# A change to a kernel

A Trainium2 kernel in raw Bass. Each change is traced through the code before it is run; then its result is given, and at the end why.

## The inputs

From the reference program:

~~~python
D_MODEL = 1024
BATCH = 1
SEQ = 256
DEPTH = 2
HEAD_DIM = 64
CONV_CH = 256
CONV_K = 31
SC_CH = 256
SC_K = 3
SWA_Q_HEADS = 4
SWA_KV_HEADS = 2
WINDOW = 128
BLOCK = 128
FOX_HEADS = 4
N_BUCKETS = 32
MAX_DISTANCE = 128
D_FF = 2816
N_BRANCH = 4
EPS = 1e-6
NEG_INF = -1e30
SWA_COLS = (SWA_Q_HEADS + 2 * SWA_KV_HEADS) * HEAD_DIM
FOX_COLS = 3 * FOX_HEADS * HEAD_DIM + FOX_HEADS
_SIZES = (CONV_CH, CONV_CH,
          SC_CH, SC_CH, SC_CH,
          SWA_Q_HEADS * HEAD_DIM, SWA_KV_HEADS * HEAD_DIM, SWA_KV_HEADS * HEAD_DIM,
          FOX_HEADS * HEAD_DIM, FOX_HEADS * HEAD_DIM, FOX_HEADS * HEAD_DIM, FOX_HEADS,
          N_BRANCH * D_MODEL)
SPLITS = tuple(int(s) for s in np.cumsum(_SIZES)[:-1])
IN_COLS = int(sum(_SIZES))
DEPTH_2 = 4
N_MIXERS = 3
MEM_LEN = 256
DA_HEADS = 8
DA_QK_DIM = 64
DA_V_DIM = 2 * DA_QK_DIM
Q_BLOCK = 128
REL_BUCKETS = 32
REL_MAX_DIST = 128
HG_EXPAND = 128
HG_HEADS = D_MODEL // HG_EXPAND
HG_V_DIM = D_MODEL // HG_HEADS
def setup_inputs(seed=0):
    out = dict(first_inputs(seed))
    for name, value in second_inputs(seed + 1).items():
        if name != "x":
            out[name + "_2"] = value
    return out
def setup_inputs(seed=0):
    import zlib
    import numpy as np
    out = dict(_drawn_inputs(seed))
    spreads = {}
    factors = {'conf_ln_b': 3.394,
     'swa_q_norm': 5.982,
     'swa_k_norm': 6.171,
     'swa_sink': 3.17,
     'fox_q_norm': 4.54,
     'fox_k_norm': 4.076,
     'norm_cross_2': 8.0,
     'norm_ffn_2': 3.164,
     'norm_mem_2': 8.0,
     'norm_final_2': 2.804,
     'da_lk1_2': 4.837,
     'da_lk2_2': 8.0,
     'da_subln_2': 4.53,
     'hg_lower_bounds_2': 6.729,
     'hg_onorm_2': 7.809,
     'sg_vnorm_2': 8.0}
    for name, (base, spread) in spreads.items():
        noise = np.random.default_rng([zlib.crc32(name.encode()), seed]).standard_normal(out[name].shape)
        drawn = base * np.exp(spread * noise) if base else spread * noise
        out[name] = __import__('jax').numpy.asarray(drawn.astype(out[name].dtype))
    for name, factor in factors.items():
        out[name] = (out[name] * factor).astype(out[name].dtype)
    return out
~~~

## The kernel

This version passes the check below. Parts that the changes do not touch are left out, as marked.

~~~python
import math
import numpy as np
import concourse.bass as bass
from concourse import mybir
F32 = mybir.dt.float32
F32R = mybir.dt.float32r
I32 = mybir.dt.int32
ALU = mybir.AluOpType
ACT = mybir.ActivationFunctionType
AX = mybir.AxisListType
P = 128
T = 256
TB = T // P
D = 1024
KD = D // P
DFF = 2816
FP = DFF // 256
UW = 2048
RING = 4
LEAD = RING - 1
L1, L2 = 2, 4
HD = 64
CK, SK = 31, 3
NB = 32
PERIOD = 384
# ... lines 26 to 32 left out
UNITS = L1 * (2 * 3 * FP + 34) + sum({"diff": 16, "hgrn": 20, "sgu": 12}[m] + 16 + 3 * FP for m in MIXERS)
# ... lines 34 to 51 left out
PCOL, NPAR = param_columns()
CCOL = {"ident": (0, P), "causal": (P, T), "reset64": (P + T, T), "reset128": (P + 2 * T, T),
# ... lines 54 to 80 left out
    for n, last in enumerate((128, 256)):
# ... lines 82 to 84 left out
def build(nc, w_units, params_d, consts_d, hot_d, rel_d, x_d, mem_d, ws_d, bs_d, out_d,
          table_d, units=UNITS, stop_after=None):
# ... lines 87 to 93 left out
    raw = sb("raw", RING * UW)
    wh = sb("wh", RING * UW, F32R)
# ... lines 96 to 98 left out
    ah = sb("ah", KD * T, F32R)
    al = sb("al", KD * T, F32R)
    full = sb("full", KD * T)
    mh = sb("mh", KD * T, F32R)
    ml = sb("ml", KD * T, F32R)
    par = sb("par", NPAR)
    con = sb("con", NCONST)
    ones = sb("ones", T)
# ... lines 107 to 116 left out
    def w(name, first, width, dt=F32):
        assert first + width <= WORK
        return sb(name, width, dt, offset=work_at + 4 * first)
# ... lines 120 to 123 left out
    sp = w("sp", 1088, 2 * (SK - 1 + T))
# ... lines 125 to 128 left out
    cum = w("cum", 10824, 3 * T)
    sq1 = w("sq1", 11592, 512)
# ... lines 131 to 136 stand in the diff
    bias2 = w("bias2", 6144, 2048)
    prob2 = w("prob2", 8192, 2048)
# ... lines 139 to 142 left out
    hv = w("hv", 6144, 2048)
    hg = w("hg", 8192, 2048)
# ... lines 145 to 155 stand in the diff
    memx = w("memx", 8192, 2048)
    def chunks(t, n=KD):
        return t[:, 0:n * T].rearrange("p (c t) -> p c t", c=n)
    def pcol(name, c=0, width=1, rows=P):
        first, size = PCOL[name]
        assert c + width <= size
        return par[0:rows, first + c:first + c + width]
    def ccol(name):
        first, size = CCOL[name]
        return con[:, first:first + size]
    ident = ccol("ident")
    G = [nc.alloc_psum_tensor(f"G{i}", [P, 512], F32) for i in range(4)]
    S = [nc.alloc_psum_tensor(f"S{i}", [P, 1024], F32) for i in range(2)]
    sem = {}
    def semaphore(name):
        sem[name] = nc.alloc_semaphore(name)
        return sem[name]
    raw_landed = [semaphore(f"raw_landed{i}") for i in range(RING)]
# ... lines 174 to 180 stand in the diff
    ones_ready = semaphore("ones_ready")
    squares_ready = semaphore("squares_ready")
    sums_ready = semaphore("sums_ready")
    input_squared = semaphore("input_squared")
    added = semaphore("added")
# ... lines 186 to 191 left out
    acts_ready = semaphore("acts_ready")
# ... lines 193 to 196 left out
    x_ready = semaphore("x_ready")
# ... lines 198 to 211 left out
    pe_to_vec = semaphore("pe_to_vec")
    cum_copied = semaphore("cum_copied")
    vec_step = semaphore("vec_step")
    act_step = semaphore("act_step")
    table_out = semaphore("table_out")
    bias_in = semaphore("bias_in")
# ... lines 218 to 224 stand in the diff
        def __init__(self):
            self.taken, self.given, self.last = {}, {}, None
        def next(self, s, k=1):
            self.taken[s.name] = self.taken.get(s.name, 0) + k
            return self.taken[s.name]
        def one(self, s):
            self.given[s.name] = self.given.get(s.name, 0) + 1
            self.last = s
            return 1
        def sofar(self, s):
            return self.given[s.name]
        def latest(self):
            return self.last, self.given[self.last.name]
# ... lines 238 to 240 left out
    for i, kind in enumerate(MIXERS):
# ... lines 242 to 246 left out
    def segments(count, peel):
        loops = (count - peel) // RING
        return count - loops * RING, loops
# ... lines 250 to 254 left out
        return [dict(nk=T, turn=range(4), frees=exp_ready) for g in range(2)]
# ... lines 256 to 274 stand in the diff
                    sp.dma_start(raw[:, j * UW:(j + 1) * UW], w_units[i * RING + j, :, :])\
                        .then_inc(raw_landed[j], 16)
            for c2 in range(KD // 2):
                sp.wait_ge(result, c2 + 1)
# ... lines 279 to 285 stand in the diff
                pool.wait_ge(high_ready, n + 1)
                pool.tensor_tensor(wl[:, j * UW:(j + 1) * UW], raw[:, j * UW:(j + 1) * UW],
                                   wh[:, j * UW:(j + 1) * UW].bitcast(F32), ALU.subtract)\
# ... lines 289 to 293 left out
        def _(pe):
            c = Seen()
            unit = [0]
            gbank, sbank = [0], [0]
# ... lines 298 to 319 left out
            def features(out, j, xh, xl, fcs=2, col=256):
                for fc in range(fcs):
                    for k in range(KD):
                        parts = [(wcut(wh, j, k * 256 + fc * P, P), wcut(wl, j, k * 256 + fc * P, P),
# ... lines 324 to 340 stand in the diff
                    if k % 2 == 0:
                        pe.wait_ge(acts, c.next(acts))
                    for tb in range(TB):
# ... lines 344 to 348 left out
            def tokens(out, j, xh, xl, first=0, width=256, base=0):
                for tb in range(TB):
                    parts = [(xh[:, k * T + tb * P:k * T + tb * P + P], xl[:, k * T + tb * P:k * T + tb * P + P],
                              wcut(wh, j, k * 256 + first, width), wcut(wl, j, k * 256 + first, width))
# ... lines 353 to 366 stand in the diff
                        ins = tokens_by_input(out, j, xh, xl, first)
                    else:
                        ins = tokens(out, j, xh, xl)
                    ins.then_inc(unit_done, 1)
                    unit[0] += 1
# ... lines 372 to 379 left out
            def keep_warm(n):
                k = gbank[0]
                if k - len(G) in gfree:
                    pe.wait_ge(*gfree[k - len(G)])
                for _ in range(n):
                    pe.matmul(G[k % len(G)][:, 0:P], ones[:, 0:P], ones[:, 0:P], start=True, stop=True)
# ... lines 386 to 395 stand in the diff
                pe.wait_ge(squares_ready, c.next(squares_ready))
# ... lines 397 to 400 left out
            def ffn():
                n0 = unit[0]
                s0, v0 = expect.get("silu_ready", 0), expect.get("gated", 0)
                g0 = gbank[0]
                def unit_of(j, u, n, free):
# ... lines 406 to 412 left out
                    ins.then_inc(unit_done, 1)
                head, loops = segments(2 * FP, 4)
# ... lines 415 to 452 left out
                head, loops = segments(FP - 2, 1)
# ... lines 454 to 506 left out
            def head_norm(src, warm):
                out = s_bank(mean_used)
                for k in range(KD):
                    if k % 4 == 0:
                        pe.wait_ge(squares_ready, c.next(squares_ready))
                    ins = pe.matmul(out[0:KD, 0:T], pick[:, KD - 1 - k:2 * KD - 1 - k],
                                    src[:, k * T:(k + 1) * T], start=k == 0, stop=k == KD - 1)
                ins.then_inc(sums_ready, 1)
                keep_warm(warm)
                pe.wait_ge(vec_to_pe, c.next(vec_to_pe))
                for half in range(2):
                    out = s_bank(copied)
                    for k in range(4):
                        hot = ident[0:KD, 4 * half + k:4 * half + k + 1].to_broadcast([KD, P])
                        ins = pe.matmul(out[:, k * T:(k + 1) * T], hot, root[0:KD, 0:T], start=True, stop=True)
                    ins.then_inc(pe_to_vec, 1)
                keep_warm(WARM["head_norm"])
# ... lines 524 to 531 left out
            def mix1(l):
# ... lines 533 to 574 left out
                def score(g, out):
                    kind, qb = ("swa", g) if g < 2 else ("fox", g - 2)
# ... lines 577 to 593 left out
                def values(g, pt):
                    kind, qb = ("swa", g) if g < 2 else ("fox", g - 2)
# ... lines 596 to 631 left out
            def diff(i):
# ... lines 633 to 641 left out
                pe.matmul(out[:, 0:2], ones[0:HD, 0:P], small[0:HD, 16:18], start=True, stop=True)\
                    .then_inc(pe_to_vec, 1)
# ... lines 644 to 660 left out
                def between(g):
                    if g % 2 == 0 and g < 6:
                        projection(2, copied, ah, al)
# ... lines 664 to 670 stand in the diff
                projection(2, copied, ah, al)
                projection(4, act_out, ah, al)
                projection(4, copied, ah, al, kind="tokens")
# ... lines 674 to 680 left out
                ins.then_inc(pe_to_vec, 1)
                keep_warm(WARM["gating"])
                for _ in LEVELS:
                    pe.wait_ge(vec_to_pe, c.next(vec_to_pe))
                    for half in range(2):
# ... lines 686 to 690 left out
                        ins.then_inc(pe_to_vec, 1)
                    keep_warm(WARM["level"])
                pe.wait_ge(vec_to_pe, c.next(vec_to_pe))
                for half in range(2):
                    out = s_bank(copied)
                    for hh in range(4):
                        h = 4 * half + hh
                        for tb in range(2):
                            o = out[:, (2 * hh + tb) * P:(2 * hh + tb + 1) * P]
                            ins = pe.matmul(o, hv[:, tb * D + h * P:tb * D + (h + 1) * P],
                                            logf[:, (2 * h + tb) * P:(2 * h + tb + 1) * P],
                                            start=True, stop=tb == 0)
                            if tb == 1:
                                ins = pe.matmul(o, hv[:, h * P:(h + 1) * P], root[:, h * P:(h + 1) * P],
# ... lines 705 to 711 stand in the diff
                projection(2, act_out, ah, al, kind="tokens")
                projection(4, act_out, ah, al)
                keep_warm(WARM["gating"])
                pe.wait_ge(vec_to_pe, c.next(vec_to_pe))
                for n in range(2):
                    out = s_bank(copied)
                    for g in range(8):
                        ins = pe.matmul(out[:, g * P:(g + 1) * P], sv[:, n * D + g * P:n * D + (g + 1) * P],
# ... lines 720 to 726 stand in the diff
                projection(2, copied, mh, ml)
                projection(4, copied, mh, ml, kind="tokens")
                projection(4, copied, ah, al, acts_ready)
# ... lines 730 to 738 left out
                def values(g, pt):
                    for half in range(2):
                        out = g_bank(mixed_in)
                        for n in range(4):
                            f = 4 * half + n
                            ins = pv(out[:, n * P:(n + 1) * P],
# ... lines 745 to 751 stand in the diff
                                onehot[0:NB + 1, n * PERIOD:(n + 1) * PERIOD], start=True, stop=True)
            ins.then_inc(pe_to_vec, 1)
            gbank[0] = 2
# ... lines 755 to 766 left out
        def _(act):
            c = Seen()
# ... lines 769 to 774 stand in the diff
                return G[(gbank[0] - 1) % len(G)]
            def s_next():
                sbank[0] += 1
                return S[(sbank[0] - 1) % len(S)]
            def high(n, j, turn):
                act.wait_ge(raw_landed[j], 16 * turn + 16)
                if not isinstance(n, int) or n >= RING:
                    act.wait_ge(unit_done, n + (1 - RING))
                act.activation(wh[:, j * UW:(j + 1) * UW], raw[:, j * UW:(j + 1) * UW], ACT.Copy)\
                    .then_inc(high_ready, 1)
            def step(k=1):
                for _ in range(k):
                    n = unit[0] + LEAD
                    if early[0]:
                        early[0] = 0
                    elif n < units:
                        high(n, n % RING, n // RING)
                    unit[0] += 1
            def warm(func):
                act.wait_ge(*c.latest())
                act.activation(small[:, 90:91], small[:, 91:92], func).then_inc(act_step, c.one(act_step))
            def squares(src, updated=True):
                for k in range(KD // 2):
                    if updated:
                        act.wait_ge(x_ready, c.next(x_ready))
# ... lines 800 to 823 stand in the diff
                act.wait_ge(*c.latest())
                warm(ACT.Sqrt)
# ... lines 826 to 842 left out
            def cut(dst=ah, pairs=range(KD // 2), src=full):
                for k in pairs:
                    act.wait_ge(full_ready, c.next(full_ready))
                    act.activation(dst[:, k * 512:(k + 1) * 512], src[:, k * 512:(k + 1) * 512],
                                          ACT.Copy).then_inc(acts_high, c.one(acts_high))
# ... lines 848 to 857 left out
                        .then_inc(act_out, c.one(act_out))
# ... lines 859 to 869 stand in the diff
                def pair(u, p, n, turn_a, turn_b, wait):
# ... lines 871 to 882 left out
                with act.Fori(0, loops) as i:
                    for u in (head, head + 2):
                        n = n0 + u
# ... lines 886 to 897 stand in the diff
                if loops - last > 0:
                    with act.Fori(0, loops - last) as i:
                        for j in range(RING):
# ... lines 901 to 906 stand in the diff
                    act.wait_ge(max_ready, c.next(max_ready))
# ... lines 908 to 934 left out
            def mix1(l):
# ... lines 936 to 990 left out
                    branch_part(k)
# ... lines 992 to 998 stand in the diff
                    act.dma_start(memx[:, :], mem_d).then_inc(memory_in, 16)
# ... lines 1000 to 1014 left out
                for k in range(2):
                    act.activation(prob2[:, k * 1024:(k + 1) * 1024], full[:, k * 1024:(k + 1) * 1024],
# ... lines 1017 to 1034 stand in the diff
                act.wait_ge(vec_to_act, c.next(vec_to_act))
                act.activation(he[:, 0:32], he[:, 0:32], ACT.Exp).then_inc(act_to_vec, c.one(act_to_vec))
# ... lines 1037 to 1042 left out
                act.wait_ge(*c.latest())
                act.activation(he[:, :], he[:, :], ACT.Exp, scale=-1.0).then_inc(act_step, c.one(act_step))
                act.wait_ge(*c.latest())
# ... lines 1046 to 1049 left out
                act.wait_ge(*c.latest())
                act.activation(he[:, :], he[:, :], ACT.Exp, scale=-1.0).then_inc(act_step, c.one(act_step))
                act.wait_ge(*c.latest())
# ... lines 1053 to 1065 left out
                for k in range(2):
                    act.activation(he[:, k * 1024:(k + 1) * 1024], hq[:, k * 1024:(k + 1) * 1024],
# ... lines 1068 to 1076 stand in the diff
                act.dma_start(sbs[:, :], bs_d.to_broadcast([P, 1024])).then_inc(bias_in, 16)
                input_root()
                act.wait_ge(vec_to_act, c.next(vec_to_act))
                for u in range(4):
                    step()
                    act.wait_ge(unit_done, unit[0])
# ... lines 1083 to 1089 left out
                act.wait_ge(*c.latest())
# ... lines 1091 to 1093 left out
                ins.then_inc(act_step, c.one(act_step))
                act.wait_ge(*c.latest())
# ... lines 1096 to 1114 stand in the diff
            unit = [0]
            gbank, sbank = [2], [0]
# ... lines 1117 to 1119 left out
            def s_next():
                sbank[0] += 1
                return S[(sbank[0] - 1) % len(S)]
            def step(k=1):
                unit[0] += k
            def bc(ap, n):
                return ap.unsqueeze(2).to_broadcast([ap.shape[0], ap.shape[1], n])
            flag = small[:, 92:93]
            def low(k, src, dsth, dstl):
                dve.wait_ge(acts_high, c.next(acts_high))
                dve.tensor_tensor(dstl[:, k * 512:(k + 1) * 512], src[:, k * 512:(k + 1) * 512],
                                     dsth[:, k * 512:(k + 1) * 512].bitcast(F32), ALU.subtract)\
                    .then_inc(acts_ready, c.one(acts_ready))
            def reciprocal_root(scale, n=1, dst=root, spare=None):
# ... lines 1134 to 1149 left out
                dve.scalar_tensor_tensor(r, t, 1.5, r, ALU.add, ALU.mult).then_inc(vec_step, c.one(vec_step))
                dve.wait_ge(vec_step, c.sofar(vec_step))
            def norm(src, gain, dsth=ah, dstl=al, dst=full):
                reciprocal_root(1.0 / D)
                for k in range(KD // 2):
# ... lines 1155 to 1160 left out
                    dve.wait_ge(*c.latest())
                    if k:
# ... lines 1163 to 1180 stand in the diff
                t, half, bank = root[:, 0:n], root[:, n:2 * n], s_next()[:, 0:n]
# ... lines 1182 to 1190 left out
                dve.scalar_tensor_tensor(rr, t, 1.5, rr, ALU.add, ALU.mult).then_inc(vec_step, c.one(vec_step))
# ... lines 1192 to 1197 left out
            def scale_units(count):
                for _ in range(count):
                    step()
                    dve.wait_ge(unit_done, unit[0])
                    bank = pairs(g_next()[:, :])
                    dve.tensor_tensor(bank, bank, along, ALU.mult).then_inc(scaled, c.one(scaled))
            def lows(src=full, dsth=ah, dstl=al):
                for k in range(KD // 2):
                    low(k, src, dsth, dstl)
            def copy_units(count, dst, tokens=False, memory=False):
                for u in range(count):
                    step()
                    dve.wait_ge(unit_done, unit[0])
# ... lines 1211 to 1218 left out
            def passed(count):
# ... lines 1220 to 1235 stand in the diff
                    s = (u // 2) % 2
                    sg, hf = full[:, s * 512:(s + 1) * 512], full[:, D + s * 512:D + (s + 1) * 512]
                    gate, value = G[(g0 + u - 1) % 4][:, :], G[(g0 + u) % 4][:, :]
                    dve.wait_ge(unit_done, n)
                    dve.tensor_tensor(pairs(gate), pairs(gate), along, ALU.mult).then_inc(scaled, 1)
                    dve.wait_ge(unit_done, n + 1)
# ... lines 1242 to 1253 left out
                head, loops = segments(2 * FP, 4)
# ... lines 1255 to 1259 left out
                for s, k in ((gated_ready, r0), (gated, v0), (gated_high, h0), (scaled, m0), (up_scaled, w0)):
                    c.given[s.name] = k + FP
# ... lines 1262 to 1276 stand in the diff
                def peak(g):
                    bank = banks[g] = s_next()
# ... lines 1279 to 1282 left out
                    dve.wait_ge(*c.latest())
                    if with_bias is not None:
# ... lines 1285 to 1288 left out
                        dve.wait_ge(*c.latest())
# ... lines 1290 to 1370 left out
            def mix1(l):
# ... lines 1372 to 1482 left out
                def place(g, k, bank):
                    first, qb = (4, g) if g < 2 else (6, g - 2)
# ... lines 1485 to 1526 left out
            def diff(i):
# ... lines 1528 to 1567 left out
                def between(g):
                    if g % 2 == 0 and g < 6:
# ... lines 1570 to 1572 left out
                        dve.wait_ge(*c.latest())
                        dve.memset(flag, 0.0).then_inc(vec_to_pe, c.one(vec_to_pe))
                attention(groups_diff(), with_bias, prob2, pt2, 0.125, place, combine=small[:, 80:81],
                          between=between)
                dve.wait_ge(*c.latest())
# ... lines 1578 to 1580 left out
                def chunk(k, r):
                    f = full[:, k * T:(k + 1) * T]
# ... lines 1583 to 1589 stand in the diff
                r, half, t = root[0:rows, 0:T], root[0:rows, T:2 * T], root[0:rows, 2 * T:3 * T]
# ... lines 1591 to 1594 left out
                dve.wait_ge(vec_step, c.sofar(vec_step))
# ... lines 1596 to 1602 stand in the diff
                    bank = s_next()
                    for k in range(4):
                        chunk(4 * half + k, bank[:, k * T:(k + 1) * T])
# ... lines 1606 to 1612 stand in the diff
                input_root()
# ... lines 1614 to 1616 left out
                dve.wait_ge(*c.latest())
                dve.memset(flag, 0.0).then_inc(vec_to_pe, c.one(vec_to_pe))
# ... lines 1619 to 1623 left out
                dve.wait_ge(*c.latest())
                for k in range(4):
# ... lines 1626 to 1632 stand in the diff
                input_root()
                lb4 = pcol("lb", 0, KD * 4).rearrange("p (c l) -> p c l", l=4)
                e4 = he[:, 0:32].rearrange("p (c l) -> p c l", l=4)
                dve.wait_ge(*c.latest())
# ... lines 1637 to 1642 left out
                dve.tensor_reduce(he[:, 32:40], e4, AX.X, ALU.add).then_inc(vec_step, c.one(vec_step))
# ... lines 1644 to 1651 left out
                for l in range(1, i + 1):
                    dve.tensor_tensor(lb, lb, e4[:, :, l], ALU.add).then_inc(vec_step, c.one(vec_step))
# ... lines 1654 to 1740 left out
                for k, lv in enumerate(LEVELS):
# ... lines 1742 to 1749 left out
                    for half in range(2):
                        dve.wait_ge(pe_to_vec, c.next(pe_to_vec))
# ... lines 1752 to 1755 left out
                dve.wait_ge(*c.latest())
                dve.memset(flag, 0.0).then_inc(vec_to_pe, c.one(vec_to_pe))
                for half in range(2):
                    dve.wait_ge(pe_to_vec, c.next(pe_to_vec))
                    dve.tensor_copy(hq[:, half * 1024:(half + 1) * 1024], s_next()[:, :])\
                        .then_inc(copied, c.one(copied))
                dve.wait_ge(*c.latest())
                dve.memset(flag, 0.0).then_inc(vec_to_act, c.one(vec_to_act))
                def chunk(k, r):
                    h, f = hq[:, k * T:(k + 1) * T], full[:, k * T:(k + 1) * T]
                    dve.tensor_tensor(h, h, r, ALU.mult).then_inc(vec_step, c.one(vec_step))
# ... lines 1767 to 1773 stand in the diff
                input_root()
                dve.memset(flag, 0.0).then_inc(vec_to_act, c.one(vec_to_act))
# ... lines 1776 to 1791 left out
                for n in range(2):
                    dve.wait_ge(pe_to_vec, c.next(pe_to_vec))
# ... lines 1794 to 1798 left out
                    dve.tensor_tensor(t, t, sbs[:, :], ALU.add).then_inc(vec_step, c.one(vec_step))
# ... lines 1800 to 1803 left out
                for k in range(4):
# ... lines 1805 to 1811 stand in the diff
            dve.wait_ge(vec_step, c.sofar(vec_step))
# ... lines 1813 to 1822 left out
            dve.memset(small[:, :], 1.0).then_inc(vec_step, c.one(vec_step))
# ... lines 1824 to 1838 stand in the diff
                    dve.wait_ge(consts_in, 16)
                    dve.wait_ge(table_out, 2 * 16)
                    consts[0] = True
# ... lines 1842 to 1847 stand in the diff
                dve.scalar_tensor_tensor(full[:, q * T:(q + 1) * T], x[:, q * T:(q + 1) * T],
# ... lines 1849 to 1874 left out
    for i, kind in enumerate(MIXERS):
# ... lines 1876 to 1890 left out
def parameters(v):
    out = np.zeros((P, NPAR), np.float32)
    def put(name, a):
        first, width = PCOL[name]
# ... lines 1895 to 1948 left out
~~~

## The check

Each version is built for the chip and then run in the instruction-level simulator with its race detector on. The run must end, and the outputs must be finite and agree with the reference within bounds. A version can fail by a data race, a semaphore race, a deadlock, NaN or inf, wrong values, a read of memory that it has not written, or a refusal by the build. The simulator fills memory that was never written with NaN and refuses most reads of bytes that still belong to an earlier tile. The race detector takes semaphore waits and drains, with what follows from them, as order. Queue order serves between TensorE's matmuls and transposes, except in the row-tile case below; on another engine it does not order a compute instruction's write after an earlier compute instruction's read, whatever the distance. It also counts as data races, when nothing orders them, two engines on one PSUM bank and 32-partition quadrant, reads included; two matmuls from different row tiles of one tiling mode into one bank and quadrant; and two Pool instructions in which different Q7 cores both read or both write the same 16 partitions, the cores being counted from each operand's start partition. A wait on an engine's compute instruction covers its earlier compute instructions. Most reads of SBUF or PSUM bytes last written under another tensor's name are refused, padding included.

## Change 1, to the kernel above

~~~diff
--- before.py
+++ after.py
@@ -131,6 +131,7 @@
     merged = w("merged", 0, 2048)
     pb = w("pb", 2048, 2048)
     bh, bl = mh, ml
+    oh, ol = w("oh", 0, 2048, F32R), w("ol", 2048, 2048, F32R)
     qf = w("qf", 0, 2048)
     kf = w("kf", 2048, 2048)
     vt = w("vt", 4096, 2048)
@@ -145,11 +146,13 @@
     he = w("he", 10240, 2048)
     qd = sb("qd", 2048, F32, offset=acts_at)
     kd = sb("kd", 2048, F32, offset=acts_at + 4 * 2048)
+    hoh, hol = w("hoh", 4096, 2048, F32R), w("hol", 8192, 2048, F32R)
     su = w("su", 0, 2048)
     sv = w("sv", 2048, 2048)
     swt = w("swt", 4096, 1024)
     sbs = w("sbs", 5120, 1024)
     stm = w("stm", 6144, 2048)
+    soh, sol = w("soh", 8192, 2048, F32R), w("sol", 10240, 2048, F32R)
     onehot = w("onehot", 10480, 2 * PERIOD)
     rel = w("rel", 11248, 16)
     trow = w("trow", 11264, 2 * PERIOD)
@@ -174,7 +177,8 @@
     high_ready = semaphore("high_ready")
     low_ready = semaphore("low_ready")
     unit_done = semaphore("unit_done")
-    x_in = semaphore("x_in")
+    x_in = [semaphore(f"x_in{k}") for k in range(KD // 2)]
+    par_in = semaphore("par_in")
     tables_in = semaphore("tables_in")
     consts_in = semaphore("consts_in")
     memory_in = semaphore("memory_in")
@@ -218,7 +222,6 @@
     trow_ready = semaphore("trow_ready")
     gate_used = semaphore("gate_used")
     columns_done = semaphore("columns_done")
-    inputs_free = semaphore("inputs_free")
     result = semaphore("result")
     stored = semaphore("stored")
     class Seen:
@@ -256,19 +259,15 @@
     with nc.Block() as block:
         @block.sync
         def _(sp):
-            sp.dma_start(x[:, :], x_d).then_inc(x_in, 16)
-            sp.dma_start(par[:, :], params_d).then_inc(x_in, 16)
+            sp.dma_start(par[:, :], params_d).then_inc(par_in, 16)
+            for k in range(KD // 2):
+                sp.dma_start(x[:, k * 512:(k + 1) * 512], x_d[:, k * 512:(k + 1) * 512]).then_inc(x_in[k], 16)
             sp.dma_start(raw[:, 0:UW], w_units[0, :, :]).then_inc(raw_landed[0], 16)
             sp.dma_start(onehot[0:NB + 1, :], hot_d).then_inc(tables_in, 16)
             sp.dma_start(rel[0:NB + 1, 0:12], rel_d).then_inc(tables_in, 16)
             for n in range(1, RING):
                 sp.dma_start(raw[:, n * UW:(n + 1) * UW], w_units[n, :, :]).then_inc(raw_landed[n], 16)
             sp.dma_start(con[:, :], consts_d).then_inc(consts_in, 16)
-            sp.wait_ge(trow_ready, 2)
-            for n, heads, first in ((0, 4, 0), (1, 8, 4)):
-                sp.dma_start(table_d[first:first + heads, :, :],
-                             trow[first:first + heads, n * PERIOD:(n + 1) * PERIOD]
-                             .unsqueeze(1).to_broadcast([heads, P, PERIOD])).then_inc(table_out, 16)
             with sp.Fori(1, units // RING) as i:
                 for j in range(RING):
                     sp.wait_ge(low_ready, RING * i + (j + 1 - RING))
@@ -279,7 +278,6 @@
                 sp.dma_start(out_d[:, 512 * c2:512 * (c2 + 1)], full[:, 512 * c2:512 * (c2 + 1)])\
                     .then_inc(stored, 16)
             sp.wait_ge(stored, 16 * (KD // 2))
-            sp.wait_ge(table_out, 2 * 16)
         @block.gpsimd
         def _(pool):
             def low(n, j):
@@ -324,17 +322,15 @@
                                   xh[:, k * T:(k + 1) * T], xl[:, k * T:(k + 1) * T])]
                         ins = product(out[:, fc * col:fc * col + T], parts, k == 0, k == KD - 1)
                 return ins
-            def features_by_input(out, j, xh, xl, acts=None, release=False):
+            def features_by_input(out, j, xh, xl, acts):
                 for k in range(KD):
-                    if acts is not None and k % 2 == 0:
+                    if k % 2 == 0:
                         pe.wait_ge(acts, c.next(acts))
                     for fc in range(2):
                         parts = [(wcut(wh, j, k * 256 + fc * P, P), wcut(wl, j, k * 256 + fc * P, P),
                                   xh[:, k * T:(k + 1) * T], xl[:, k * T:(k + 1) * T])]
                         ins = product(out[:, fc * 256:fc * 256 + T], parts, k == 0 and fc == 0, k == KD - 1,
                                       skip_group_check=True)
-                    if release and k % 2 == 1 and k < KD - 1:
-                        ins.then_inc(inputs_free, 1)
                 return ins
             def tokens_by_input(out, j, xh, xl, acts):
                 for k in range(KD):
@@ -353,14 +349,14 @@
                              for k in range(KD)]
                     ins = product(out[:, base + tb * width:base + (tb + 1) * width], parts, True, True)
                 return ins
-            def projection(count, by, xh, xl, acts=None, kind="features", release=False):
+            def projection(count, by, xh, xl, acts=None, kind="features"):
                 for u in range(count):
                     j = unit[0] % RING
                     out = g_bank(by)
                     pe.wait_ge(low_ready, unit[0] + 1)
-                    first, freeing = acts if u == 0 else None, release and u == count - 1
-                    if kind == "features" and (first is not None or freeing):
-                        ins = features_by_input(out, j, xh, xl, first, freeing)
+                    first = acts if u == 0 else None
+                    if kind == "features" and first is not None:
+                        ins = features_by_input(out, j, xh, xl, first)
                     elif kind == "features":
                         ins = features(out, j, xh, xl)
                     elif first is not None:
@@ -386,10 +382,12 @@
             def row_sums():
                 out = s_bank(mean_used)
                 pe.wait_ge(added, c.next(added))
-                pe.matmul(out[:, 0:T], ones[:, 0:P], full[:, 0:T], start=True, stop=True)
+                for k in range(2):
+                    pe.matmul(out[:, 0:T], ones[:, 0:P], full[:, k * T:(k + 1) * T], start=k == 0, stop=k == 1)
                 for tb in range(TB):
-                    ins = pe.matmul(out[:, T + tb:T + tb + 1], full[:, tb * P:(tb + 1) * P], ones[:, 0:1],
-                                    start=True, stop=True)
+                    for k in range(2):
+                        ins = pe.matmul(out[:, T + tb:T + tb + 1], full[:, k * T + tb * P:k * T + (tb + 1) * P],
+                                        ones[:, 0:1], start=k == 0, stop=k == 1)
                 ins.then_inc(sums_ready, 1)
             def block_sums(matrix, src, n):
                 out = s_bank(mean_used)
@@ -664,7 +662,7 @@
                         pe.wait_ge(vec_to_pe, c.next(vec_to_pe))
                 attention(groups_diff(), score, values, prob2, pt2, between)
                 head_norm(prob2, WARM["head_norm"])
-                projection(4, x_ready, ah, al, acts_ready, release=True)
+                projection(4, x_ready, oh, ol, acts_ready)
             def hgrn(i):
                 projection(2, copied, ah, al, acts_ready)
                 row_sums()
@@ -705,7 +703,7 @@
                                                 start=False, stop=True)
                     ins.then_inc(pe_to_vec, 1)
                 head_norm(he, WARM["head_norm"])
-                projection(4, x_ready, ah, al, acts_ready, release=True)
+                projection(4, x_ready, hoh, hol, acts_ready)
             def sgu(i):
                 projection(2, act_out, ah, al, acts_ready, kind="tokens")
                 row_sums()
@@ -720,7 +718,7 @@
                                         swt[:, g * P:(g + 1) * P], start=True, stop=True)
                     ins.then_inc(pe_to_vec, 1)
                 keep_warm(WARM["gating"])
-                projection(4, x_ready, ah, al, acts_ready, release=True)
+                projection(4, x_ready, soh, sol, acts_ready)
             def cross(i):
                 projection(2, copied, mh, ml)
                 row_sums()
@@ -745,7 +743,7 @@
                                      lambda kc: vt[:, kc * D + f * P:kc * D + (f + 1) * P], pt, f // 2, T)
                         ins.then_inc(mixed, 1)
                 attention(groups_cross(), score, values, prob2, pt2)
-                projection(4, x_ready, ah, al, acts_ready, release=True)
+                projection(4, x_ready, oh, ol, acts_ready)
             pe.wait_ge(tables_in, 2 * 16)
             for n in range(2):
                 ins = pe.matmul(G[n][0:12, 0:PERIOD], rel[0:NB + 1, 0:12],
@@ -769,6 +767,7 @@
             unit = [0]
             early = [0]
             inputs_read = [0]
+            owed = [0]
             gbank, sbank = [2], [0]
             def g_next():
                 gbank[0] += 1
@@ -800,24 +799,32 @@
                     act.activation(full[:, k * 512:(k + 1) * 512], src[:, k * 512:(k + 1) * 512],
                                           ACT.Square).then_inc(squares_ready, c.one(squares_ready))
                 warm(ACT.Sqrt)
+            def first_high(n):
+                act.wait_ge(raw_landed[n], 16)
+                act.activation(wh[:, n * UW:(n + 1) * UW], raw[:, n * UW:(n + 1) * UW], ACT.Copy)\
+                    .then_inc(high_ready, 1)
             def cut_input(gain):
                 if inputs_read[0]:
                     act.wait_ge(unit_done, inputs_read[0])
                 for k in range(KD // 2):
-                    if not inputs_read[0] and unit[0]:
-                        if k < KD // 2 - 1:
-                            act.wait_ge(inputs_free, c.next(inputs_free))
-                        else:
-                            act.wait_ge(unit_done, unit[0])
                     act.wait_ge(x_ready, c.next(x_ready))
                     for q in (2 * k, 2 * k + 1):
                         ins = act.activation(ah[:, q * T:(q + 1) * T], x[:, q * T:(q + 1) * T], ACT.Copy,
                                              scale=pcol(gain, q))
                     ins.then_inc(acts_high, c.one(acts_high))
-                for k in range(2):
-                    ins = act.activation(full[:, k * 1024:(k + 1) * 1024], x[:, k * 1024:(k + 1) * 1024],
-                                         ACT.Square)
-                ins.then_inc(input_squared, c.one(input_squared))
+                    if owed[0] and owed[0] >= KD // 2 - k:
+                        owed[0] -= 1
+                        step()
+                first_sum = S[sbank[0] % len(S)]
+                if not unit[0]:
+                    first_high(0)
+                    first_high(1)
+                for k in range(KD // 2):
+                    to = full[:, k * 512:(k + 1) * 512] if k else first_sum[:, 512:1024]
+                    act.activation(to, x[:, k * 512:(k + 1) * 512], ACT.Square)\
+                        .then_inc(input_squared, c.one(input_squared))
+                if not unit[0]:
+                    first_high(2)
                 if unit[0] + LEAD < units:
                     high(unit[0] + LEAD, (unit[0] + LEAD) % RING, (unit[0] + LEAD) // RING)
                 early[0] = 1
@@ -859,11 +866,16 @@
             def passed(count):
                 step(count)
                 gbank[0] += count
+            def out_units():
+                owed[0] = KD // 2
+                gbank[0] += KD // 2
             def ffn(gain):
+                cut_input(gain)
                 n0, v0, m0 = unit[0], c.taken.get("gated", 0), c.taken.get("scaled", 0)
-                cut_input(gain)
                 input_root()
                 warm(ACT.Silu)
+                if not n0:
+                    send_tables()
                 early[0] = 0
                 g0 = gbank[0]
                 head, loops = segments(2 * FP, 4)
@@ -886,12 +898,12 @@
                         pair(u, 2 * i + u // 2, RING * i + n, i + (n + LEAD) // RING,
                              i + (n + LEAD + 1) // RING, True)
                 unit[0] += 2 * FP
-                inputs_read[0] = unit[0]
                 gbank[0] += 2 * FP
                 c.next(gated, FP)
                 c.next(scaled, FP)
                 sbank[0] += 2
-                head, loops = segments(FP, 0)
+                inputs_read[0] = unit[0]
+                head, loops = segments(FP - 1, 0)
                 step(head)
                 n = unit[0] + LEAD
                 last = 1 if n + RING * loops > units else 0
@@ -901,6 +913,7 @@
                             high(RING * i + (n + j), (n + j) % RING, i + (n + j) // RING)
                 unit[0] += RING * (loops - last)
                 step(RING * last)
+                owed[0] = 1
             def exps(groups, probs, scale, sink=None, between=None, late=False):
                 def exp(g):
                     spec, bank = groups[g], s_next()
@@ -992,7 +1005,7 @@
                 c.next(gate_used, 2)
                 cut(bh, src=merged)
                 inputs_read[0] = unit[0]
-                passed(4)
+                out_units()
             def diff(i):
                 cut_input(f"norm_mix{i}")
                 if i == 0:
@@ -1017,18 +1030,18 @@
                                    ACT.Square).then_inc(squares_ready, 1)
                 inverse_root(1, 1.0 / P, rows=KD)
                 sbank[0] += 2
-                cut()
-                inputs_read[0] = 0
-                passed(4)
+                inputs_read[0] = unit[0]
+                cut(oh)
+                out_units()
             def cross(i):
                 cut_input(f"norm_cross{i}")
                 passed(2)
                 input_root()
                 passed(2 + 4 + 4)
+                inputs_read[0] = unit[0]
                 exps([dict(s, outs=2) for s in groups_cross()], prob2, 1.0 / 16)
-                cut()
-                inputs_read[0] = 0
-                passed(4)
+                cut(oh)
+                out_units()
             def hgrn(i):
                 cut_input(f"norm_mix{i}")
                 input_root()
@@ -1068,9 +1081,9 @@
                                    ACT.Square).then_inc(squares_ready, 1)
                 inverse_root(1, 1.0 / P, rows=KD)
                 sbank[0] += 2
-                cut()
-                inputs_read[0] = 0
-                passed(4)
+                inputs_read[0] = unit[0]
+                cut(hoh)
+                out_units()
             def sgu(i):
                 cut_input(f"norm_mix{i}")
                 act.dma_start(swt[:, :], ws_d).then_inc(bias_in, 16)
@@ -1096,19 +1109,22 @@
                 act.activation(small[:, 20:22], small[:, 20:22], ACT.Sqrt, scale=1.0 / D,
                                       bias=small[:, 0:1]).then_inc(act_to_vec, c.one(act_to_vec))
                 sbank[0] += 2
-                cut()
-                inputs_read[0] = 0
-                passed(4)
+                inputs_read[0] = unit[0]
+                cut(soh)
+                out_units()
+            def send_tables():
+                act.wait_ge(trow_ready, 2)
+                for n, heads, first in ((0, 4, 0), (1, 8, 4)):
+                    act.dma_start(table_d[first:first + heads, :, :],
+                                  trow[first:first + heads, n * PERIOD:(n + 1) * PERIOD]
+                                  .unsqueeze(1).to_broadcast([heads, P, PERIOD])).then_inc(table_out, 16)
             act.wait_ge(ones_ready, 3)
-            act.wait_ge(x_in, 2 * 16)
-            for n in range(LEAD):
-                act.wait_ge(raw_landed[n], 16)
-                act.activation(wh[:, n * UW:(n + 1) * UW], raw[:, n * UW:(n + 1) * UW], ACT.Copy)\
-                    .then_inc(high_ready, 1)
+            act.wait_ge(par_in, 16)
             for kind, blk, l, which in stages:
                 {"ffn": lambda: ffn(ffn_params(blk, l, which)[0]), "mix1": lambda: mix1(l), "diff": lambda: diff(l),
                  "hgrn": lambda: hgrn(l), "sgu": lambda: sgu(l), "cross": lambda: cross(l)}[kind]()
             norm(x, None)
+            act.wait_ge(table_out, 2 * 16)
         @block.vector
         def _(dve):
             c = Seen()
@@ -1163,18 +1179,26 @@
                         low(k - 1, dst, dsth, dstl)
                 low(KD // 2 - 1, dst, dsth, dstl)
             def cut_input(gain):
-                for k in range(KD // 2):
+                def low_part(k):
                     dve.wait_ge(acts_high, c.next(acts_high))
                     for q in (2 * k, 2 * k + 1):
                         ins = dve.scalar_tensor_tensor(al[:, q * T:(q + 1) * T], x[:, q * T:(q + 1) * T],
                                                        pcol(gain, q), ah[:, q * T:(q + 1) * T].bitcast(F32),
                                                        ALU.mult, ALU.subtract)
                     ins.then_inc(acts_ready, c.one(acts_ready))
+                for k in range(KD // 2):
+                    update[0](k)
+                    if k:
+                        low_part(k - 1)
+                low_part(KD // 2 - 1)
+                total = S[sbank[0] % len(S)][:, 512:1024]
                 dve.wait_ge(input_squared, c.next(input_squared))
-                for half in (1024, 512, 256):
-                    s = added if half == T else vec_step
-                    dve.tensor_tensor(full[:, 0:half], full[:, 0:half], full[:, half:2 * half], ALU.add)\
-                        .then_inc(s, c.one(s))
+                for k in range(1, KD // 2):
+                    dve.wait_ge(input_squared, c.next(input_squared))
+                    last = k == KD // 2 - 1
+                    s = added if last else vec_step
+                    dve.tensor_tensor(full[:, 0:512] if last else total, total, full[:, k * 512:(k + 1) * 512],
+                                      ALU.add).then_inc(s, c.one(s))
                     dve.wait_ge(s, c.sofar(s))
             def input_root():
                 n = T + TB
@@ -1220,16 +1244,27 @@
                 step(count)
                 gbank[0] += count
             def residual_units():
-                for u in range(4):
+                def one(u):
                     step()
                     dve.wait_ge(unit_done, unit[0])
                     xs = x[:, u * 512:(u + 1) * 512]
                     dve.tensor_tensor(xs, g_next()[:, :], xs, ALU.add).then_inc(x_ready, c.one(x_ready))
+                update[0] = one
+            def first_input(k):
+                dve.wait_ge(x_in[k], 16)
+                dve.wait_ge(*c.latest())
+                dve.memset(flag, 0.0).then_inc(x_ready, c.one(x_ready))
+            update = [first_input]
             def ffn(gain, factor):
                 r0, s0, v0 = (c.given.get("gated_ready", 0), c.taken.get("silu_ready", 0),
                               c.given.get("gated", 0))
                 h0, m0, w0 = (c.given.get(s, 0) for s in ("gated_high", "scaled", "up_scaled"))
                 cut_input(gain)
+                if not unit[0]:
+                    dve.wait_ge(pe_to_vec, c.next(pe_to_vec))
+                    for n in range(2):
+                        dve.tensor_copy(trow[0:12, n * PERIOD:(n + 1) * PERIOD], G[n][0:12, 0:PERIOD])\
+                            .then_inc(trow_ready, c.one(trow_ready))
                 input_root()
                 n0, g0 = unit[0], gbank[0]
                 def pair(u, p, n, at_p, static):
@@ -1262,15 +1297,16 @@
                 c.next(silu_ready, FP)
                 unit[0] += 3 * FP
                 gbank[0] += 2 * FP
-                y = [s_next(), s_next()]
-                for k in range(KD // 2):
+                y, done = [s_next(), s_next()], unit[0]
+                def one(k):
                     if k < KD // 2 - 1:
                         dve.wait_ge(columns_done, c.next(columns_done))
                     else:
-                        dve.wait_ge(unit_done, unit[0])
+                        dve.wait_ge(unit_done, done)
                     xs = x[:, k * 512:(k + 1) * 512]
                     dve.scalar_tensor_tensor(xs, y[k // 2][:, (k % 2) * 512:(k % 2 + 1) * 512], factor, xs,
                                                 ALU.mult, ALU.add).then_inc(x_ready, c.one(x_ready))
+                update[0] = one
             def attention(groups, with_bias, probs, pt, scale, place, sink=None, combine=None,
                           between=None, late=False):
                 banks = {}
@@ -1583,7 +1619,7 @@
                     s = full_ready if k % 2 else vec_step
                     dve.scalar_tensor_tensor(f, f, small[:, 81:82], r, ALU.mult, ALU.mult)\
                         .then_inc(s, c.one(s))
-                head_norm(chunk)
+                head_norm(chunk, oh, ol)
                 residual_units()
             def head_roots(rows, width):
                 bank = s_next()[0:rows, 0:T]
@@ -1596,7 +1632,7 @@
                 dve.tensor_tensor(t, t, half, ALU.mult).then_inc(vec_step, c.one(vec_step))
                 dve.wait_ge(vec_step, c.sofar(vec_step))
                 dve.scalar_tensor_tensor(r, t, 1.5, r, ALU.add, ALU.mult).then_inc(vec_to_pe, c.one(vec_to_pe))
-            def head_norm(chunk):
+            def head_norm(chunk, dsth, dstl):
                 head_roots(KD, P)
                 for half in range(2):
                     dve.wait_ge(pe_to_vec, c.next(pe_to_vec))
@@ -1606,7 +1642,7 @@
                     dve.wait_ge(*c.latest())
                     dve.memset(flag, 0.0).then_inc(copied, c.one(copied))
                     dve.wait_ge(copied, c.sofar(copied))
-                lows()
+                lows(full, dsth, dstl)
             def cross(i):
                 cut_input(f"norm_cross{i}")
                 copy_units(2, kf, memory=True)
@@ -1626,7 +1662,7 @@
                     dve.wait_ge(*c.latest())
                     dve.memset(flag, 0.0).then_inc(full_ready, c.one(full_ready))
                     dve.wait_ge(*c.latest())
-                lows()
+                lows(full, oh, ol)
                 residual_units()
             def hgrn(i):
                 cut_input(f"norm_mix{i}")
@@ -1767,7 +1803,7 @@
                     dve.wait_ge(vec_step, c.sofar(vec_step))
                     s = full_ready if k % 2 else vec_step
                     dve.scalar_tensor_tensor(f, h, pcol("onorm"), f, ALU.mult, ALU.mult).then_inc(s, c.one(s))
-                head_norm(chunk)
+                head_norm(chunk, hoh, hol)
                 residual_units()
             def sgu(i):
                 cut_input(f"norm_mix{i}")
@@ -1805,7 +1841,7 @@
                     dve.wait_ge(*c.latest())
                     dve.memset(flag, 0.0).then_inc(full_ready, c.one(full_ready))
                     dve.wait_ge(*c.latest())
-                lows()
+                lows(full, soh, sol)
                 residual_units()
             dve.memset(ones[:, :], 1.0).then_inc(ones_ready, c.one(ones_ready))
             dve.memset(pick[:, :], 0.0).then_inc(vec_step, c.one(vec_step))
@@ -1824,15 +1860,7 @@
             dve.wait_ge(vec_step, c.sofar(vec_step))
             dve.memset(small[:, 0:1], EPS).then_inc(ones_ready, c.one(ones_ready))
             dve.wait_ge(ones_ready, c.sofar(ones_ready))
-            dve.wait_ge(pe_to_vec, c.next(pe_to_vec))
-            for n in range(2):
-                dve.tensor_copy(trow[0:12, n * PERIOD:(n + 1) * PERIOD], G[n][0:12, 0:PERIOD])\
-                    .then_inc(trow_ready, c.one(trow_ready))
-            dve.wait_ge(x_in, 2 * 16)
-            for k in range(KD // 2):
-                dve.wait_ge(*c.latest())
-                dve.memset(flag, 0.0).then_inc(x_ready, c.one(x_ready))
-                dve.wait_ge(*c.latest())
+            dve.wait_ge(par_in, 16)
             consts = [False]
             for kind, blk, l, which in stages:
                 if kind != "ffn" and not consts[0]:
@@ -1842,6 +1870,8 @@
                 {"ffn": lambda: ffn(*ffn_params(blk, l, which)), "mix1": lambda: mix1(l),
                  "diff": lambda: diff(l), "hgrn": lambda: hgrn(l), "sgu": lambda: sgu(l),
                  "cross": lambda: cross(l)}[kind]()
+            for k in range(KD // 2):
+                update[0](k)
             reciprocal_root(1.0 / D)
             for q in range(KD):
                 s = result if q % 2 else vec_step
~~~

### Trace

1. Hunks in order.
- New F32R names `oh/ol` (work 0, 2048), `hoh/hol` (4096, 8192) and `soh/sol` (8192, 10240).
- `x_in` becomes four semaphores, `par_in` is new, and `inputs_free` goes.
- SP loads `par` first, then x in four pieces. The table stores move to the ACT queue (`send_tables`).
- PE loses `release`. `row_sums` sums two T-wide pieces of `full`. Out projections read the new pairs.
- ACT gains `first_high`, `owed` and `out_units`. The first square goes to `S[...][:, 512:1024]`, and the `ffn` tail peels one unit.
- DVE defers residual updates through `update[0]`, folds the sums in PSUM, and copies `trow` after the first cut.

2. Work area. `oh` covers `qf/merged`, and `ol` covers `kf/pb`. In `diff` and `cross`, can ACT write `oh` while PE still reads `qf`? `cut` waits `full_ready`. In `cross` it is given after `attention` ends on DVE, and in `diff` by the head-norm chunks, later still. The scores have then been consumed. The next writer of `qf` follows `x_ready`, hence the `unit_done` of the out units. In `sgu`, 8192 to 12288 clears `stm` (6144 to 8192), `swt` and `sbs`. In `hgrn`, `hol` lies on `hg` and `he` stays clear at 10240. The names at 4096 are left out, but `hoh` is written only after `full_ready`, which follows the PE head norm.

3. Who writes the new names? ACT `cut(oh)` writes the high part. DVE `lows(full, oh, ol)` waits `acts_high` and writes `ol`. PE waits `acts_ready` per pair for unit 0, and four pairs cover all 2048 columns. The same holds for `hoh/hol` and `soh/sol`. Reads happen under the written names.

4. Reuse of `ah`, now that `inputs_free` is gone. `diff`, `hgrn` and `sgu` set `inputs_read[0] = unit[0]` before the out units, so `act.wait_ge(unit_done, inputs_read[0])` covers every reader of `ah/al`. In `cross`, passed(2) and passed(10) give 12 units, and PE projects 2+2+4+4 = 12. In `hgrn`, `qd/kd` lie on `ah/al`. PE reads them before the head norm, and the x update waits for a later unit. This closes.

5. Owed steps after an out projection, with first out unit u. Highs up to u+2 exist. `x_ready` 1 needs unit u only. ACT cuts piece 0, then `step()` issues high(u+3), which waits `unit_done` >= u, already met. `x_ready` 4 needs unit u+3, whose high was issued at k=0. The remaining trips issue u+4, u+5 and u+6, waiting for u+1, u+2 and u+3. Then the early high(u+7) waits for u+4, the count after all four. No cycle.

6. `ffn` tail. FP = 11 and `segments(10, 0)` gives head 2, loops 2. That is 2+8 units plus one owed = 11. With owed = 1, `owed[0] >= KD // 2 - k` holds at k=3 only. At the last stage, n0+33 = units and n = n0+27, so n+8 = n0+35 > units and last = 1. The loop issues n0+27 to n0+30, and the static steps issue 31 and 32. The owed step left undone would have no high to issue. `n0` is now read after `cut_input`, so it includes the owed steps.

7. Start. ACT waits `ones_ready` and `par_in`. DVE `first_input(0)` waits `x_in[0]` and its own latest increment, then raises `x_ready`. ACT cuts, DVE does update(1), then `low_part(0)`. ACT issues first_high 0, 1, then squares, 2, then high(3), in the order Pool counts `high_ready`. PE unit 0 needs `low_ready` 1 and the pairs, both reachable. The `flag` memsets are separated by `c.latest()` waits.

8. PSUM sum. ACT writes S[b][:, 512:1024], with b the next bank on ACT and on DVE, neither counter being advanced. After an `ffn`, could DVE still read `y` there? ACT squares only after four `x_ready`, which follow all four `y` reads. DVE waits `input_squared` 1 and 2, adds piece 1 into `total`, waits 3 and adds piece 2, then waits 4 and writes piece 3's sum to `full[:, 0:512]`. It waits after each add. Each add has one PSUM input, and the PSUM writes are fp32: legal. PE `row_sums` writes S[b][:, 0:258], a different 2 KiB bank, after `added`.

9. `row_sums` flags. Columns 0:256 have start at k=0 and stop at k=1. Then column 256 has start and stop, then column 257. A start clears the bank's bits, not its data, as the Trainium skill's PSUM page states, and each group is finished before the next start. The sum covers eight pieces: four 512-wide pieces folded, then two T halves. The wider read 256:512 is ordered before later Silu writes by the PE `sums_ready` increment that precedes the root.

10. DVE counters. `one(u)` runs inside the next `cut_input`, before any other `g_next` or `step`, so bank and unit agree. For `ffn`, `done` is captured at 3*FP and `y` is taken early. x is rewritten only after the previous squares, which `input_squared` covers. The final loop runs `update[0](k)` before `reciprocal_root`, and ACT `norm` takes four `x_ready`.

11. Tables. PE fills G[0] and G[1] and raises `pe_to_vec`. DVE now copies them after `added`. PE starts at gbank 2, so units 0 and 1 use G[2] and G[3], and unit 2 writes G[0]. Previously `acts_ready` followed the copy and ordered it; now it comes before the copy. Is unit 2 held? It needs a free-bank entry on `trow_ready`. PE lines after `gbank[0] = 2`, and the body of `unit_of`, are left out. The printed lines show `gfree` lookups by k-4 and banks 0 and 1 counted as taken, which fits entries for them, but do not show them. This stays open as the main risk.

12. `send_tables` waits `trow_ready` 2 after ACT's root. DVE's copies precede its own root and need only `pe_to_vec`: no cycle. DVE waits `table_out` 32 before the first non-ffn stage, and ACT waits it at the end. Reuse of `trow` bytes by `sq1` comes after that.

13. Weighing. Counts, banks and handshakes agree wherever printed. The riskiest new access is DVE's late read of G[0]/G[1] beside PE's unit 2. `trow_ready` would close it, but the closing line is not printed. The riskiest printed access, ACT's square into S, is closed by `act.wait_ge(x_ready, c.next(x_ready))`. The forecast is a pass, with a data race on G[0] as the alternative.

Verdict before the run: it passes the check (chance of passing: 68 in 100).

### Result

The version passed the check. It also gave the right result on a Trainium2 chip.

## Why change 1 passed

A near version failed with a data race:

~~~text
RaceCondition: Single-core race (core 0)
READ(raw_49) without proper synchronization with prior op WRITE(raw_49) that updates raw_landed3 to 288, but this READ only waited on raw_landed3 >= 272. The prior op is SDMA packets on HWDGE queue of SP (qSPDynamicHW) engines 0,1,2,3,4,5,6,7,8,9,10,11,12,13,14,15 (#79 on engine 0).
Prior Instruction I-166 :  SP DMACopy out=[dt.float32@raw_49_set+6144:[[8192, 128], [1, 2048]], R64[SP_bcreg0_lo:SP_bcreg0_hi]] in=[dt.float32@w_units_set:R[SP_tmp_164][[2048, 128], [1, 2048]], R64[SP_bcreg0_lo:SP_bcreg0_hi]] queue=qSPDynamicHW mode=Copy oob_is_err=True cce_op=AluOpType.bypass single_packet=False ant_dge_precooked=True  update:S[raw_landed3]+=16
[cut]
~~~

From that version to this one:

~~~diff
--- before.py
+++ after.py
@@ -871,6 +871,6 @@
                 gbank[0] += KD // 2
             def ffn(gain):
+                cut_input(gain)
                 n0, v0, m0 = unit[0], c.taken.get("gated", 0), c.taken.get("scaled", 0)
-                cut_input(gain)
                 input_root()
                 warm(ACT.Silu)
~~~

The easiest place to break is where ACT's `ffn` samples its unit counter. After a mixer, `out_units` sets `owed[0] = KD // 2`, which is 4, and those four `step()` calls now run inside `cut_input`. The loop then computes its waits from `n0`: the turn is `i + (n + LEAD) // RING`, and `high` waits for `16 * turn + 16`. Because `cut_input(gain)` now stands before `n0, v0, m0 = unit[0], ...`, `n0` includes the owed units.

The near version read `n0` first. Four units too few is exactly one ring turn with `RING = 4`: the slot stays right, but the turn is one low. The message shows this. On slot 3, 272 = 16·16 + 16 is unit 67's load, and 288 = 16·17 + 16 is unit 71's. The read had waited only for the old load, and nothing ordered it after SP's DMA that writes the new one. The message cuts off the reader. It is likely the first pair of the `ffn` after `mix1`: 33 + 34 = 67 units come before it if the stages run in that order (the list is left out), and 67 + LEAD + 1 = 71.

The rule comes from the message: a read needs proper synchronization with the prior write, here a wait for the value that the write produces. The DMA skill page agrees that only the full count means that all data landed.

The trace in hindsight. The forecast was right. Step 6 holds the deciding fact: "`n0` is now read after `cut_input`, so it includes the owed steps". It did not carry that into the `raw_landed` turn, where four missed units would cost 16 on the wait, and step 13 named other accesses as the riskiest.

Recounted: the tail is 2 + 8 + 1 = 11 units, `cross` has 2 + 2 + 4 + 4 = 12, and the owed highs run from u+3 to u+6.

Step 11 rested on left-out lines about what frees G[0]. The pass shows that the checker found no race there, and it leaves the closing line unseen. Step 2 also left the `hgrn` names at 4096 to unseen lines, and step 12 took the first stage to be an `ffn`.

To carry over. When a change defers steps of a shared unit counter into a later helper, check that every snapshot of the counter that should include those steps is taken after that helper, and work out the semaphore value each snapshot yields. A slip of exactly one ring length keeps the slot right and makes only the wait too low.
